# A change to a kernel

A Trainium2 kernel in raw Bass. Each change is traced through the code before it is run; then its result is given, and at the end why.

## The inputs

From the reference program:

~~~python
D_MODEL = 1024
BATCH = 1
SEQ = 1024
DEPTH = 1
N_ATTN_HEADS = 8
HEAD_DIM = 64
ATTN_WIDTH = N_ATTN_HEADS * HEAD_DIM
CONV_GROUPS = 8
CONV_WIDTH = 512
CONV_K = 3
D_FF = 4 * D_MODEL
PLE_DIM = 256
Q_BLOCK = 128
EPS = 1e-6
SPLIT_SIZES = (ATTN_WIDTH, ATTN_WIDTH, ATTN_WIDTH, CONV_WIDTH, CONV_WIDTH, CONV_WIDTH, D_MODEL, D_MODEL)
SPLIT_POINTS = tuple(int(v) for v in np.cumsum(SPLIT_SIZES)[:-1])
D_IN = sum(SPLIT_SIZES)
DEPTH_2 = 2
N_MEM = 256
BLOCK_Q = 128
MIX_WIDTH = D_MODEL
MEM_WIDTH = D_MODEL // 4
MAIN_WIDTH = MIX_WIDTH - MEM_WIDTH
MEM_HEADS = 4
MEM_DIM = MEM_WIDTH // MEM_HEADS
MLA_V = 64
MLA_HEADS = MAIN_WIDTH // MLA_V
MLA_NOPE = 64
MLA_ROPE = 32
MLA_QK = MLA_NOPE + MLA_ROPE
Q_LORA = 384
KV_LORA = 256
ROPE_THETA = 10000.0
MAX_POS_OFFSET = 4096
FOX_DIM = 64
FOX_HEADS = MAIN_WIDTH // FOX_DIM
N_A = (DEPTH_2 + 1) // 2
N_B = DEPTH_2 // 2
A_IN = Q_LORA + KV_LORA + MLA_ROPE + MEM_WIDTH + MIX_WIDTH
_drawn_inputs = setup_inputs
def setup_inputs(seed=0):
    out = dict(first_inputs(seed))
    for name, value in second_inputs(seed + 1).items():
        if name != "x":
            out[name + "_2"] = value
    return out
def setup_inputs(seed=0):
    import zlib
    import numpy as np
    out = dict(_drawn_inputs(seed))
    spreads = {}
    factors = {'g_ple': 8.0,
     'norm_pre_2': 5.145,
     'norm_post_2': 7.744,
     'mem_norm_2': 8.0,
     'q_norm_a_2': 8.0,
     'kv_norm_a_2': 8.0}
    for name, (base, spread) in spreads.items():
        noise = np.random.default_rng([zlib.crc32(name.encode()), seed]).standard_normal(out[name].shape)
        drawn = base * np.exp(spread * noise) if base else spread * noise
        out[name] = __import__('jax').numpy.asarray(drawn.astype(out[name].dtype))
    for name, factor in factors.items():
        out[name] = (out[name] * factor).astype(out[name].dtype)
    return out
~~~

## The kernel

This version passes the check below. Parts that the changes do not touch are left out, as marked.

~~~python
from contextlib import ExitStack
import numpy as np
import concourse.bass as bass
from concourse import mybir
F32 = mybir.dt.float32
F32R = mybir.dt.float32r
I32 = mybir.dt.int32
ALU = mybir.AluOpType
ACT = mybir.ActivationFunctionType
AX = mybir.AxisListType
P = 128
S = 1024
D = 1024
KT = D // P
HALF = 512
N_MEM = 256
EPS = 1e-6
SB_PAIRS = 4
# ... lines 19 to 22 left out
FOX_PAIRS = 6
MAIN_TILES = 6
# ... lines 25 to 29 left out
C_ID, C_ONE, C_TRI, C_REST = 0, 128, 256, 384
C_MASK01, C_CAP, C_NEG = 512, 768, 1024
# ... lines 32 to 34 left out
N_CONST = 1554
# ... lines 36 to 47 left out
class Tally:
    def __init__(self):
        self.counts = {}
    def now(self, what):
        return self.counts.get(what if isinstance(what, str) else id(what), 0)
    def take(self, what, k=1):
        before = self.now(what)
        self.counts[what if isinstance(what, str) else id(what)] = before + k
# ... lines 56 to 62 stand in the diff
    def sem(name):
        return ctx.enter_context(nc.semaphore(name))
    con = sb("con", [P, N_CONST], F32)
    vec = sb("vec", [P, N_VEC], F32)
    tri_r = sb("tri_r", [P, P], F32R)
    rest_r = sb("rest_r", [P, P], F32R)
    id_r = sb("id_r", [P, P], F32R)
    neg_r = sb("neg_r", [P, 2, 256], F32R)
    zero_r = sb("zero_r", [P, P], F32R)
    neg_flat = neg_r[:, :, :].rearrange("p a b -> p (a b)")
# ... lines 73 to 81 left out
    hh = sb("hh", [P, KT, S], F32R)
    hl = sb("hl", [P, KT, S], F32R)
# ... lines 84 to 87 left out
    def at(unit, name, shape, dt, extra=0):
        with ExitStack() as s:
            if unit or extra:
                s.enter_context(nc.sbuf_tensor(name + "_below", [P, unit * UNIT // 4 + extra // 4], F32))
            t = s.enter_context(nc.sbuf_tensor(name, shape, dt))
        return t
    assert region + UNITS * UNIT <= nc.sbuf_usable_end, (region, nc.sbuf_usable_end)
    gate_t = z_t
    ident, ones = con[:, C_ID:C_ID + P], con[:, C_ONE:C_ONE + P]
    x_t = at(0, "x_t", [P, KT, S], F32)
    y_t = at(8, "y_t", [P, KT, S], F32)
# ... lines 99 to 114 stand in the diff
    cv = at(19, "cv", [P, S], F32)
    mix_t = at(16, "mix_t", [P, KT, S], F32)
# ... lines 117 to 126 left out
    km_h = [at(18 + 2 * i, f"km_h{i}", [P, 2, N_MEM], F32R) for i in range(2)]
    km_l = [at(18 + 2 * i, f"km_l{i}", [P, 2, N_MEM], F32R, 2048) for i in range(2)]
# ... lines 129 to 143 left out
    trig = at(18, "trig", [P, S], F32)
# ... lines 145 to 151 stand in the diff
    a_base, a_head, b_all = at(1, "a_base", [P, S], F32), at(2, "a_head", [P, S], F32R), at(3, "b_all", [P, S], F32R)
    fx, fe, fone = at(12, "fx", [P, S], F32), at(13, "fe", [P, S], F32), at(14, "fone", [P, S], F32)
    y_h, y_l = at(0, "y_h", [P, KT, S], F32R), at(8, "y_l", [P, KT, S], F32R)
    gt = [at(16 + i, f"gt{i}", [P, S], F32) for i in range(2)]
    go = [at(22 + i, f"go{i}", [P, S], F32) for i in range(4)]
    ps = ctx.enter_context(nc.psum_tensor("ps", [P, 2, S], F32))
    aux = ctx.enter_context(nc.psum_tensor("aux", [P, 2, HALF], F32))
    ob = ctx.enter_context(nc.psum_tensor("ob", [P, 2, HALF], F32))
    init_in, x_in, p_in, m_in, pos_in, xold_in = map(sem, ("init_in", "x_in", "p_in", "m_in", "pos_in", "xold_in"))
    raw_in, out_in = [sem(f"raw_in{i}") for i in range(2)], [sem(f"out_in{i}") for i in range(4)]
    ot_out, spill_done, end_out = map(sem, ("ot_out", "spill_done", "end_out"))
    w_high, w_split, slab_begun, work_done = map(sem, ("w_high", "w_split", "slab_begun", "work_done"))
    work_free = [sem(f"work_free{i}") for i in range(2)]
    act_end, dve_end, act_chain, dve_chain = map(sem, ("act_end", "dve_end", "act_chain", "dve_chain"))
    const_ready = sem("const_ready")
    high_ready, tile_ready, tile_split = map(sem, ("high_ready", "tile_ready", "tile_split"))
    sq_ready, sq_used, rt_ready, diag_ready = map(sem, ("sq_ready", "sq_used", "rt_ready", "diag_ready"))
    nt_ready, nh_ready, norm_ready = map(sem, ("nt_ready", "nh_ready", "norm_ready"))
    upd_ready, final_ready = map(sem, ("upd_ready", "final_ready"))
# ... lines 171 to 176 stand in the diff
    ahead_ready, fox_ready = map(sem, ("ahead_ready", "fox_ready"))
    gate_out, gate_in = [sem(f"gate_out{i}") for i in range(2)], sem("gate_in")
    block = ctx.enter_context(nc.Block())
    def barrier(eng, t, me):
        eng.drain().then_inc(me, 1)
        n = t.next("end")
# ... lines 183 to 193 stand in the diff
        for n in range(4 * heads + 1):
            h, c = divmod(n, 4)
# ... lines 196 to 199 left out
    MEMORY = ({(1, 0): "q"}, 2)
    LATENT = ({(0, 0): "q", (0, 1): "kv", (0, 2): "vt"}, 1)
    FOX = ({(0, 0): "q", (0, 1): "k", (1, 0): "v", (1, 1): "vt"}, 2)
# ... lines 203 to 205 left out
    def _(sp):
# ... lines 207 to 242 left out
    def _(pe):
        t = Tally()
        def work():
            w = t.take("work")
            if w >= 2:
                pe.wait_ge(work_free[w % 2], w // 2)
            return w, w % 2
        def evacuated(w):
            pe.wait_ge(work_free[w % 2], w // 2 + 1)
# ... lines 252 to 256 left out
        def proj(w, sl, ks, rh, rl, n=S, ready=None):
# ... lines 258 to 269 left out
        def product(ks, rh, rl, n=S, ready=None, sl=None):
            sl = slab() if sl is None else sl
            w, slot = work()
            proj(slot, sl, ks, rh, rl, n, ready)
            return w
        def transposes(src, n):
            w, slot = work()
            for j in range(n):
                m = pe.transpose(ps[:, slot, j * P:(j + 1) * P], src[:, j * P:(j + 1) * P], ident)
            m.then_inc(work_done, 1)
            return w
        def norm_stats(ktiles, n):
# ... lines 282 to 291 left out
            m.then_inc(work_done, 1)
# ... lines 293 to 295 left out
        pe.wait_ge(init_in, 32)
# ... lines 297 to 361 stand in the diff
        for m in range(KT):
# ... lines 363 to 369 stand in the diff
        def from_split(ktiles):
            base = t.take(tile_split, ktiles)
            return lambda i: pe.wait_ge(tile_split, base + i + 1)
        ready = from_split(KT)
# ... lines 374 to 377 left out
        ready = norm_tiles(KT)
# ... lines 379 to 394 left out
        ready = from_split(2)
# ... lines 396 to 404 left out
        ready = norm_tiles(KT)
        for layer in range(2):
# ... lines 407 to 414 left out
        ready = norm_tiles(KT)
        def attend(heads, pieces, project, q_of, k_of, v_of, rows, keys_of, causal, bias=None):
# ... lines 417 to 482 left out
                    project(piece, following)
# ... lines 484 to 490 stand in the diff
            for m in range(KT):
                product(range(KT), hh, hl)
# ... lines 493 to 498 left out
        for _ in range(5):
# ... lines 500 to 516 left out
        for piece in ("q", "kv", "vt"):
# ... lines 518 to 523 left out
        ready = norm_tiles(KT)
        memory_attention(1, ready)
        product(range(KT), hh, hl)
        def fox_piece(piece, pair):
# ... lines 528 to 530 left out
            else:
# ... lines 532 to 538 stand in the diff
        output()
        assert t.now("slab") == TOTAL_SLABS, (t.now("slab"), TOTAL_SLABS)
    vcol = lambda c, rows=slice(0, P): vec[rows, c:c + 1]
    ccol = lambda c, rows=slice(0, P): con[rows, c:c + 1]
    LO, HI = slice(0, 64), slice(64, P)
    @block.scalar
    def _(act):
        t = Tally()
        def work():
            w = t.take("work")
            act.wait_ge(work_done, w + 1)
            return w, w % 2
        def skip(n=1):
            t.take("work", n)
        def evacuated(w):
            act.wait_ge(work_free[w % 2], w // 2 + 1)
        def chain(ins):
            ins.then_inc(act_chain, 1)
            act.wait_ge(act_chain, t.next(act_chain))
        def copy(out_, in_, scale=1.0):
            return act.activation(out_, in_, ACT.Copy, scale=scale)
        def take_out(dst, func=ACT.Copy, n=S, **kw):
            w, slot = work()
            act.activation(dst, ps[:, slot, 0:n], func, **kw).then_inc(work_free[slot], 1)
            return w
        def norm_stats(src, ktiles, n, d, ready=None):
# ... lines 565 to 572 left out
            act.activation(rt[:, 0:n // P], ps[:, slot, 0:n // P], ACT.Sqrt, bias=ccol(C_EPS), scale=1.0 / d).then_inc(rt_ready, 1)
            skip()
        def norm_tiles(ktiles, n, dst):
            for k in range(ktiles):
                act.wait_ge(nt_ready, t.next(nt_ready))
                copy(dst[:, k, :], nt[k % 2][:, 0:n]).then_inc(nh_ready, 1)
# ... lines 579 to 585 stand in the diff
        act.wait_ge(init_in, 32)
        act.wait_ge(x_in, 16 * KT)
# ... lines 588 to 635 stand in the diff
            w = t.take("work")
            evacuated(w)
            copy(c_h[:, j, :], cv[:, :]).then_inc(high_ready, 1)
# ... lines 639 to 695 left out
        for layer in range(2):
# ... lines 697 to 706 left out
        def attend(heads, pieces, project, keys_of, tile_of):
            def turned():
                g = t.take("pt")
                act.wait_ge(pt_done, g + 1)
                copy(pt_h[g % 2][:, :], aux[:, g % 2, :]).then_inc(pth_ready, 1)
            for now, before, piece, following in attention_steps(heads, pieces):
                groups = keys_of(before % 4) // 256 if before is not None else 0
                for i in range(2):
                    if i < groups:
                        turned()
                    if now is not None:
                        keys = keys_of(now % 4)
                        w = t.take("work")
                        j = (2 * now + i) % 4
                        act.wait_ge(nm_ready, t.next(nm_ready))
                        act.activation(prob[now % 2][i][:, 0:keys], ps[:, w % 2, 0:keys], ACT.Exp, bias=nm[:, j:j + 1],
                                       scale=1.0, accum_out=rsum[:, j:j + 1]).then_inc(work_free[w % 2], 1)
                for _ in range(2, groups):
                    turned()
                if before is not None:
                    h, c = divmod(before, 4)
                    rows = (LO, HI)[h % 2]
                    o = t.take("oa")
                    act.wait_ge(oa_done, o + 1)
                    if c == 0 and h % 2 == 0:
                        if t.now(ot_out) > 0:
                            act.wait_ge(ot_out, t.now(ot_out))
                    copy(ot[rows, c * 256:(c + 1) * 256], ob[0:64, o % 2, 0:256]).then_inc(oa_taken, 1)
                    if c == 3 and h % 2 == 1:
                        act.wait_ge(oa_taken, t.now("oa"))
                        act.dma_start(spill_out[tile_of(h // 2)], ot[:, :]).then_inc(ot_out, 16)
                        t.take(ot_out, 16)
# ... lines 739 to 746 stand in the diff
                    act.wait_ge(gate_out[m % 2], 16 * (m // 2))
                w = take_out(gt[m % 2][:, :], ACT.Silu)
                evacuated(w)
                act.dma_start(spill_gate[m], gt[m % 2][:, :]).then_inc(gate_out[m % 2], 16)
# ... lines 751 to 822 left out
        for piece in ("q", "kv", "vt"):
# ... lines 824 to 826 left out
        ready = updated()
# ... lines 828 to 833 left out
        w, slot = work()
        act.preload_act_table_set("natural_log_exp_and_others")
        act.activation(fx[:, :], ps[:, slot, :], ACT.Identity, bias=vcol(V_BF)).then_inc(work_free[slot], 1)
        evacuated(w)
        chain(act.activation(fe[:, :], fx[:, :], ACT.Abs))
        chain(act.activation(fe[:, :], fe[:, :], ACT.Exp, scale=-1.0))
# ... lines 840 to 846 stand in the diff
            elif piece == "v":
                take_out(fvt[:, :])
            else:
                w, slot = work()
                copy(vf[pair % 2][0][:, :, :], ps[:, slot, :].rearrange("p (k f) -> p k f", k=8)).then_inc(high_ready, 1)
        act.wait_ge(fox_ready, 1)
        for piece in ("q", "k", "v", "vt"):
# ... lines 854 to 857 left out
    def _(dve):
        t = Tally()
        def work():
            w = t.take("work")
            dve.wait_ge(work_done, w + 1)
            return w, w % 2
        def skip(n=1):
            t.take("work", n)
        def evacuated(w):
            dve.wait_ge(work_free[w % 2], w // 2 + 1)
# ... lines 868 to 870 left out
        def chain(ins):
            dve.wait_ge(dve_chain, link(ins))
        def low(dst, src, hi):
            return dve.tensor_tensor(dst, src, hi.bitcast(F32), ALU.subtract)
        def low_out(dst, hi, slot_src, slot):
            dve.wait_ge(high_ready, t.next(high_ready))
            low(dst, slot_src, hi).then_inc(work_free[slot], 1)
# ... lines 878 to 909 left out
        def update(ysrc, xsrc, dst, gain, ready=upd_ready):
            w, slot = norm_stats(KT, S)
            before = None
            for k in range(KT + 1):
                if k < KT:
                    now = link(dve.scalar_tensor_tensor(out=ysrc[:, k, :], in0=ysrc[:, k, :], scalar=vcol(gain + k),
                                                        in1=ps[:, slot, :], op0=ALU.mult, op1=ALU.mult))
                if k > 0:
                    dve.wait_ge(dve_chain, before)
                    dve.tensor_tensor(dst[:, k - 1, :], xsrc[:, k - 1, :], ysrc[:, k - 1, :], ALU.add).then_inc(ready, 1)
                before = now
            dve.drain().then_inc(work_free[slot], 1)
        def zero_pads(pads):
            for q in pads:
# ... lines 924 to 930 stand in the diff
                i = dve.scalar_tensor_tensor(out=q_low[rows, h, :], in0=ps[rows, slot, :], scalar=SCALE_64,
                                             in1=q_high[rows, h, :].bitcast(F32), op0=ALU.mult, op1=ALU.subtract)
            i.then_inc(work_free[slot], 1)
        dve.wait_ge(init_in, 32)
        for dst, c in ((tri_r, C_TRI), (rest_r, C_REST), (id_r, C_ID)):
# ... lines 936 to 1001 stand in the diff
            w2, slot = work()
            evacuated(w)
            dve.tensor_tensor(cu[:, 2:2 + S], ps[:, slot, :], cc[:, :], ALU.mult).then_inc(work_free[slot], 1)
# ... lines 1005 to 1068 left out
        for layer in range(2):
# ... lines 1070 to 1079 left out
        def attend(heads, pieces, project, keys_of, forget=False):
# ... lines 1081 to 1101 left out
            for now, before, piece, following in attention_steps(heads, pieces):
# ... lines 1103 to 1114 left out
                    if i + 2 < groups:
                        turned()
# ... lines 1117 to 1124 stand in the diff
            if not gates_here:
                dve.wait_ge(gate_in, 16)
# ... lines 1127 to 1140 left out
        def rope(slot, dst):
            chain(dve.tensor_tensor(dst[64:96, :], ps[64:96, slot, :], trig[64:96, :], ALU.mult))
# ... lines 1143 to 1149 stand in the diff
        a0, a1, a2 = (a[HI, :] for a in ang)
        chain(dve.tensor_copy(a0, posi[HI, :]))
# ... lines 1152 to 1157 left out
        c1 = 6.28125
# ... lines 1159 to 1167 left out
        w, slot = work()
# ... lines 1169 to 1192 left out
        for piece in ("q", "kv", "vt"):
            latent_piece(piece, 0)
        attend(MLA_HEADS, LATENT, latent_piece, lambda c: (c + 1) * 256)
# ... lines 1196 to 1202 stand in the diff
        dve.wait_ge(ln_ready, t.next(ln_ready))
        chain(dve.scalar_tensor_tensor(out=fe[:, :], in0=fx[:, :], scalar=0.0, in1=fe[:, :], op0=ALU.min, op1=ALU.subtract))
        chain(dve.tensor_tensor_scan(out=fx[:, :], data0=fone[:, :], data1=fe[:, :], initial=0.0, op0=ALU.mult, op1=ALU.add))
        chain(dve.tensor_copy(b_all[:, :], fx[:, :]))
        chain(dve.tensor_copy(a_base[0:32, :], b_all[0:32, :].bitcast(F32)))
        chain(dve.tensor_tensor(a_base[32:64, :], fx[32:64, :], b_all[32:64, :].bitcast(F32), ALU.subtract))
# ... lines 1209 to 1220 stand in the diff
            elif piece == "v":
                skip()
# ... lines 1223 to 1226 left out
        for piece in ("q", "k", "v", "vt"):
# ... lines 1228 to 1236 left out
    for at, a, b in cols:
# ... lines 1238 to 1243 left out
    for pair in range(SB_PAIRS):
# ... lines 1245 to 1261 left out
    for layer in range(2):
# ... lines 1263 to 1274 left out
    for pair in range(FOX_PAIRS):
# ... lines 1276 to 1281 left out
    for at, g in gains:
# ... lines 1283 to 1291 left out
    before = i[:, None] < i[None, :]
# ... lines 1293 to 1311 left out
def kernel(**inputs):
# ... lines 1313 to 1315 left out
    arrays = {
# ... lines 1317 to 1327 left out
        "pos": np.ascontiguousarray(a["positions_2"][0]),
    }
# ... lines 1330 to 1335 stand in the diff
    program(nc, *args)
    r = run_bass_kernel_spmd(nc, [arrays], core_ids=[0])
    return np.ascontiguousarray(r.results[0]["out_t"].T)[None]
~~~

## The check

Each version is built for the chip and then run in the instruction-level simulator with its race detector on. The run must end, and the outputs must be finite and agree with the reference within bounds. A version can fail by a data race, a semaphore race, a deadlock, NaN or inf, wrong values, a read of memory that it has not written, or a refusal by the build. The simulator fills memory that was never written with NaN and refuses most reads of bytes that still belong to an earlier tile.

## Change 1, to the kernel above

~~~diff
--- before.py
+++ after.py
@@ -56,7 +56,7 @@
         return before
     def next(self, what, k=1):
         return self.take(what, k) + k
-def program(nc, wall, vecs, consts, xt, pt, memt, pos, spill_x, spill_out, spill_gate, out):
+def program(nc, wall, vecs, consts, xt, pt, memt, pos, spill_x, spill_o, spill_out, spill_gate, out):
     ctx = ExitStack()
     def sb(name, shape, dt):
         return ctx.enter_context(nc.sbuf_tensor(name, shape, dt))
@@ -99,16 +99,20 @@
     sq = [at(22 + i, f"sq{i}", [P, S], F32) for i in range(2)]
     nt = [at(24 + i, f"nt{i}", [P, S], F32) for i in range(2)]
     acc = at(26, "acc", [P, S], F32)
+    pads = [(at(8 + 4 * i, f"qp_h{i}", [P, 2, S], F32R), at(10 + 4 * i, f"qp_l{i}", [P, 2, S], F32R)) for i in range(2)]
+    ks = [(at(2 + 2 * i, f"k_h{i}", [P, S], F32R), at(3 + 2 * i, f"k_l{i}", [P, S], F32R)) for i in range(2)]
+    vs = [(at(u, f"v_h{u}", [P, 8, P], F32R), at(u + 1, f"v_l{u}", [P, 8, P], F32R)) for u in (6, 16)]
+    vts = [at(u, f"vt{u}", [P, S], F32) for u in (6, 16)]
+    op_h, op_l = at(0, "op_h", [P, S], F32R), at(1, "op_l", [P, S], F32R)
+    op_out = at(0, "op_out", [P, 2, S], F32)
+    zb = [at(18 + i, f"zb{i}", [P, 2, HALF], F32) for i in range(3)]
+    pw_l = [at(18 + i, f"pw_l{i}", [P, 2, HALF], F32R) for i in range(3)]
+    eb = [at(21 + i, f"eb{i}", [P, 2, HALF], F32) for i in range(3)]
+    sp_l = [at(21 + i, f"sp_l{i}", [P, 2, HALF], F32R) for i in range(3)]
+    sp_h = [at(24 + i, f"sp_h{i}", [P, 2, HALF], F32R) for i in range(2)]
+    pw_h = at(26, "pw_h", [P, 2, HALF], F32R)
     o_h, o_l = at(0, "o_h", [P, 4, S], F32R), at(4, "o_l", [P, 4, S], F32R)
-    qp_h, qp_l = at(8, "qp_h", [P, 2, S], F32R), at(10, "qp_l", [P, 2, S], F32R)
-    k_h, k_l = at(12, "k_h", [P, S], F32R), at(13, "k_l", [P, S], F32R)
-    vp_h, vp_l = at(14, "vp_h", [P, 2, 8, P], F32R), at(16, "vp_l", [P, 2, 8, P], F32R)
-    zb = [at(18 + i, f"zb{i}", [P, 2, HALF], F32) for i in range(2)]
-    eb = at(20, "eb", [P, 2, HALF], F32)
-    vt = at(20, "vt", [P, S], F32)
-    sp_h = [at(21 + i, f"sp_h{i}", [P, 2, HALF], F32R) for i in range(2)]
-    sp_l = [at(23 + i, f"sp_l{i}", [P, 2, HALF], F32R) for i in range(2)]
-    pw_h, pw_l = at(25, "pw_h", [P, 2, HALF], F32R), at(26, "pw_l", [P, 2, HALF], F32R)
+    o_all = at(0, "o_all", [P, 2, 4, S], F32)
     c_h, c_l = at(8, "c_h", [P, 4, S], F32R), at(12, "c_l", [P, 4, S], F32R)
     cc = at(16, "cc", [P, S], F32)
     cu = at(17, "cu", [P, 2 + S], F32)
@@ -145,7 +149,6 @@
     qf = at(19, "qf", [P, S], F32)
     ang = [at(22 + i, f"ang{i}", [P, S], F32) for i in range(3)]
     posi = at(25, "posi", [P, S], I32)
-    qf_pad = ((qp_h, qp_l), (at(12, "qp2_h", [P, 2, S], F32R), at(14, "qp2_l", [P, 2, S], F32R)))
     kf = [(at(4 + 2 * i, f"kf_h{i}", [P, S], F32R), at(5 + 2 * i, f"kf_l{i}", [P, S], F32R)) for i in range(2)]
     vf = [(at(18 + 2 * i, f"vf_h{i}", [P, 8, P], F32R), at(19 + 2 * i, f"vf_l{i}", [P, 8, P], F32R)) for i in range(2)]
     fvt = at(0, "fvt", [P, S], F32)
@@ -171,6 +174,8 @@
     ln_ready, sp_ready, sph_ready, spl_ready = map(sem, ("ln_ready", "sp_ready", "sph_ready", "spl_ready"))
     tri_done, d_ready, pwh_ready, pwl_ready = map(sem, ("tri_done", "d_ready", "pwh_ready", "pwl_ready"))
     av_done, oh_ready, o_ready = map(sem, ("av_done", "oh_ready", "o_ready"))
+    abs_ready, ea_ready, pw_ready, rest_done = map(sem, ("abs_ready", "ea_ready", "pw_ready", "rest_done"))
+    op_left, o_in = map(sem, ("op_left", "o_in"))
     nm_ready, p_ready, pn_ready, pt_done = map(sem, ("nm_ready", "p_ready", "pn_ready", "pt_done"))
     pth_ready, ptl_ready, oa_done, oa_taken = map(sem, ("pth_ready", "ptl_ready", "oa_done", "oa_taken"))
     table_ready, sin_ready, qn_ready, rope_ready = map(sem, ("table_ready", "sin_ready", "qn_ready", "rope_ready"))
@@ -183,11 +188,32 @@
         eng.wait_ge(act_end, n)
         eng.wait_ge(dve_end, n)
     SB_UNITS = []
-    for chunk in range(2):
-        for kb in range(4 * chunk + 3, -1, -1):
-            first = min(max(kb * P - chunk * HALF, 0), HALF - 256)
-            SB_UNITS.append((chunk, kb, first, HALF - first))
+    for pair in range(SB_PAIRS):
+        for chunk in range(2):
+            for kb in range(4 * chunk + 3, -1, -1):
+                first = min(max(kb * P - chunk * HALF, 0), HALF - 256)
+                SB_UNITS.append((pair, chunk, kb, first, HALF - first))
     NU = len(SB_UNITS)
+    SB_PIECES = {2: "q", 4: "k", 6: "v", 8: "vt"}
+    def sb_piece(step):
+        if 0 <= step < NU:
+            pair, u = divmod(step, NU // SB_PAIRS)
+            if u in SB_PIECES and pair + 1 < SB_PAIRS:
+                return SB_PIECES[u], pair + 1
+        return None, None
+    def sb_works(t):
+        w, z_work, piece_work = t.now("work"), {0: t.now("work")}, {}
+        for step in range(NU + 3):
+            if step + 1 < NU:
+                w += 1
+                z_work[step + 1] = w
+            if sb_piece(step)[0]:
+                w += 1
+                piece_work[step] = w
+        z_work["end"] = w + 1
+        return z_work, piece_work
+    def first_of_chunk(u):
+        return SB_UNITS[u][2] == 4 * SB_UNITS[u][1] + 3
     def attention_steps(heads, pieces):
         table, group = pieces
         steps = []
@@ -297,65 +323,75 @@
         norm_stats(KT, S)
         ready = norm_tiles(KT)
         pe.wait_ge(const_ready, 1)
-        for pair in range(SB_PAIRS):
-            for _ in range(2):
-                product(range(KT), hh, hl, ready=ready)
-                ready = None
-            w = product(range(KT), hh, hl)
-            evacuated(w)
-            w = transposes(vt, 8)
-            evacuated(w)
-            def z_unit(u):
-                chunk, kb, first, n = SB_UNITS[u]
-                w, slot = work()
-                for h in range(2):
-                    for j, (l, r) in enumerate(((k_h, qp_h), (k_l, qp_h), (k_h, qp_l))):
-                        q0 = chunk * HALF + first
-                        m = pe.matmul(ps[:, slot, h * HALF:h * HALF + n], l[:, kb * P:(kb + 1) * P],
-                                      r[:, h, q0:q0 + n], start=(j == 0), stop=(j == 2))
-                m.then_inc(work_done, 1)
-            def suffix(u, tri):
-                chunk, kb, first, n = SB_UNITS[u]
-                for h in range(2):
-                    for r in (sp_h[u % 2], sp_l[u % 2]):
-                        m = pe.matmul(aux[:, h, first:first + n], tri[:, :], r[:, h, 0:n],
-                                      start=False, stop=True, skip_group_check=True)
-                return m
-            def clear_sums():
-                for h in range(2):
-                    pe.matmul(aux[:, h, :], zero_r[:, :], neg_flat, start=True, stop=True, skip_group_check=True)
-            def av(u):
-                chunk, kb, first, n = SB_UNITS[u]
-                pe.wait_ge(pwl_ready, t.next(pwl_ready))
-                o = t.o_chunk % 2
-                if kb == 4 * chunk + 3:
-                    if t.o_chunk >= 2:
-                        pe.wait_ge(o_ready, t.o_chunk - 1)
-                    pe.matmul(ob[:, o, :], zero_r[:, :], neg_flat, start=True, stop=True, skip_group_check=True)
-                for h in range(2):
-                    for l, r in ((vp_h, pw_h), (vp_l, pw_h), (vp_h, pw_l)):
-                        m = pe.matmul(ob[:, o, first:first + n], l[:, h, kb, :], r[:, h, 0:n],
-                                      start=False, stop=True, skip_group_check=True)
-                m.then_inc(av_done, 1)
-                if kb == 0:
-                    t.o_chunk += 1
-            if pair == 0:
-                t.o_chunk = 0
-            z_unit(0)
-            for u in range(NU + 1):
-                if u + 1 < NU:
-                    z_unit(u + 1)
-                if u > 0:
-                    pe.wait_ge(d_ready, t.next(d_ready))
-                if u < NU:
-                    if SB_UNITS[u][1] == 4 * SB_UNITS[u][0] + 3:
-                        clear_sums()
-                    else:
-                        suffix(u - 1, rest_r)
-                    pe.wait_ge(spl_ready, t.next(spl_ready))
-                    suffix(u, tri_r).then_inc(tri_done, 1)
-                if u > 0:
-                    av(u - 1)
+        made = {}
+        def sb_project(piece, pair):
+            if piece == "vt":
+                evacuated(made["v", pair])
+                made[piece, pair] = transposes(vts[pair % 2], 8)
+            else:
+                made[piece, pair] = product(range(KT), hh, hl, ready=ready if (piece, pair) == ("q", 0) else None)
+        def logits(u):
+            pair, chunk, kb, first, n = SB_UNITS[u]
+            if u % (NU // SB_PAIRS) == 0:
+                evacuated(made["q", pair])
+                evacuated(made["k", pair])
+            w, slot = work()
+            k, q = ks[pair % 2], pads[pair % 2]
+            for h in range(2):
+                for j, (a, b) in enumerate(((0, 0), (1, 0), (0, 1))):
+                    q0 = chunk * HALF + first
+                    m = pe.matmul(ps[:, slot, h * HALF:h * HALF + n], k[a][:, kb * P:(kb + 1) * P],
+                                  q[b][:, h, q0:q0 + n], start=(j == 0), stop=(j == 2))
+            m.then_inc(work_done, 1)
+        def suffix(u, tri):
+            first, n = SB_UNITS[u][3:]
+            for h in range(2):
+                for r in (sp_h[u % 2], sp_l[u % 3]):
+                    m = pe.matmul(aux[:, h, first:first + n], tri[:, :], r[:, h, 0:n],
+                                  start=False, stop=True, skip_group_check=True)
+            return m
+        def clear(banks):
+            for h in range(2):
+                m = pe.matmul(banks[:, h, :], zero_r[:, :], neg_flat, start=True, stop=True, skip_group_check=True)
+            return m
+        def av(u):
+            pair, chunk, kb, first, n = SB_UNITS[u]
+            pe.wait_ge(pwl_ready, u + 1)
+            if first_of_chunk(u):
+                if t.now("chunks") > 0:
+                    pe.wait_ge(o_ready, t.now("chunks"))
+                t.take("chunks")
+                if chunk == 0:
+                    evacuated(made["vt", pair])
+                clear(ob)
+            v = vs[pair % 2]
+            for h in range(2):
+                for a, r in ((0, pw_h), (1, pw_h), (0, pw_l[u % 3])):
+                    m = pe.matmul(ob[0:64, h, first:first + n], v[a][:, kb, h * 64:(h + 1) * 64], r[:, h, 0:n],
+                                  start=False, stop=True, skip_group_check=True)
+            m.then_inc(av_done, 1)
+        for piece in ("q", "k", "v", "vt"):
+            sb_project(piece, 0)
+        logits(0)
+        clear(aux)
+        for step in range(NU + 3):
+            if step >= 3:
+                av(step - 3)
+            if step + 1 < NU:
+                logits(step + 1)
+            if 2 <= step < NU + 1:
+                u = step - 2
+                pe.wait_ge(d_ready, u + 1)
+                if first_of_chunk(u + 1):
+                    clear(aux).then_inc(rest_done, 1)
+                else:
+                    suffix(u, rest_r).then_inc(rest_done, 1)
+            if 1 <= step <= NU:
+                pe.wait_ge(spl_ready, step)
+                suffix(step - 1, tri_r).then_inc(tri_done, 1)
+            piece, pair = sb_piece(step)
+            if piece:
+                sb_project(piece, pair)
         for j in range(CONV_TILES):
             for _ in range(3):
                 product(range(KT), hh, hl)
@@ -363,7 +399,7 @@
             product(range(KT), hh, hl)
             product(range(KT), hh, hl)
             sl = slab()
-            product(range(4), o_h, o_l, sl=sl, ready=(lambda i: pe.wait_ge(o_ready, 2 * SB_PAIRS)) if m == 0 else None)
+            product(range(4), o_h, o_l, sl=sl, ready=(lambda i: pe.wait_ge(o_in, 16)) if m == 0 else None)
             product(range(4, 8), c_h, c_l, sl=sl,
                     ready=(lambda i: pe.wait_ge(tile_split, CONV_TILES)) if m == 0 else None)
         t.take(tile_split, CONV_TILES)
@@ -484,7 +520,7 @@
         def memory_attention(layer, ready):
             product(range(KT), hh, hl, ready=ready)
             attend(4, MEMORY, lambda piece, pair: product(range(KT), hh, hl),
-                   lambda h: [q[:, h % 2, :] for q in qf_pad[h // 2]], lambda h: (km_h[layer][:, h // 2, :], km_l[layer][:, h // 2, :]),
+                   lambda h: [q[:, h % 2, :] for q in pads[h // 2]], lambda h: (km_h[layer][:, h // 2, :], km_l[layer][:, h // 2, :]),
                    lambda h, kb: (vm_h[layer][:, kb, h * 64:h * 64 + 64], vm_l[layer][:, kb, h * 64:h * 64 + 64]),
                    P, lambda c: N_MEM, False)
         def gates():
@@ -532,7 +568,7 @@
                 state[piece] = product(range(KT), hh, hl)
         for piece in ("q", "k", "v", "vt"):
             fox_piece(piece, 0)
-        attend(2 * FOX_PAIRS, FOX, fox_piece, lambda h: [q[:, h % 2, :] for q in qf_pad[h // 2 % 2]], lambda h: kf[h // 2 % 2],
+        attend(2 * FOX_PAIRS, FOX, fox_piece, lambda h: [q[:, h % 2, :] for q in pads[h // 2 % 2]], lambda h: kf[h // 2 % 2],
                lambda h, kb: [v[:, kb, h % 2 * 64:h % 2 * 64 + 64] for v in vf[h // 2 % 2]],
                P, lambda c: (c + 1) * 256, True, (a_head, b_all))
         gates()
@@ -579,7 +615,7 @@
         def updated():
             base = t.take(upd_ready, KT)
             return lambda i: act.wait_ge(upd_ready, base + i + 1)
-        def q_pair(q=qp_h):
+        def q_pair(q):
             w, slot = work()
             copy(q[LO, 0, :], ps[LO, slot, :], SCALE_64)
             copy(q[HI, 1, :], ps[HI, slot, :], SCALE_64).then_inc(high_ready, 1)
@@ -588,48 +624,73 @@
         norm_stats(x_t, KT, S, D)
         norm_tiles(KT, S, hh)
         act.preload_act_table_set("natural_log_exp_and_others")
-        for pair in range(SB_PAIRS):
-            q_pair()
-            w, slot = work()
-            copy(k_h[:, :], ps[:, slot, :]).then_inc(high_ready, 1)
-            take_out(vt[:, :])
-            w, slot = work()
-            tiles = ps[:, slot, :].rearrange("p (k f) -> p k f", k=8)
-            copy(vp_h[:, 0, :, 0:64], tiles[:, :, 0:64])
-            copy(vp_h[:, 1, :, 64:P], tiles[:, :, 64:P]).then_inc(high_ready, 1)
-            d_base, spl_base, av_base = t.take(d_ready, NU), t.take(spl_ready, NU), t.take(av_done, NU)
-            for u in range(NU + 2):
-                if u < NU:
-                    n = SB_UNITS[u][3]
-                    w = t.take("work")
-                    evacuated(w)
-                    if spl_base + u > 0:
-                        act.wait_ge(spl_ready, spl_base + u)
-                    z, e = zb[u % 2][:, :, 0:n], eb[:, :, 0:n]
-                    chain(act.activation(e, z, ACT.Abs))
-                    chain(act.activation(e, e, ACT.Exp, scale=-1.0))
-                if 0 < u <= NU:
-                    nb = SB_UNITS[u - 1][3]
-                    zp = zb[(u - 1) % 2][:, :, 0:nb]
-                    act.wait_ge(d_ready, d_base + u)
-                    act.activation(zp, zp, ACT.Exp).then_inc(act_chain, 1)
-                    exp_done = t.next(act_chain)
-                if u < NU:
-                    act.activation(e, e, ACT.Ln, bias=ccol(C_ONE), scale=1.0).then_inc(ln_ready, 1)
-                if 0 < u <= NU:
-                    act.wait_ge(act_chain, exp_done)
-                    if av_base + u > 1:
-                        act.wait_ge(av_done, av_base + u - 1)
-                    copy(pw_h[:, :, 0:nb], zp).then_inc(pwh_ready, 1)
-                if u < NU:
-                    act.wait_ge(sp_ready, t.next(sp_ready))
-                    copy(sp_h[u % 2][:, :, 0:n], e).then_inc(sph_ready, 1)
-                if u >= 2 and SB_UNITS[u - 2][1] == 0:
-                    o = t.take("o_chunk")
-                    if av_base + u > 1:
-                        act.wait_ge(av_done, av_base + u - 1)
-                    c = SB_UNITS[u - 2][0]
-                    copy(o_h[:, pair, c * HALF:(c + 1) * HALF], ob[:, o % 2, :]).then_inc(oh_ready, 1)
+        def sb_take(piece, pair):
+            if piece == "q":
+                q_pair(pads[pair % 2][0])
+            elif piece == "k":
+                w, slot = work()
+                copy(ks[pair % 2][0][:, :], ps[:, slot, :]).then_inc(high_ready, 1)
+            elif piece == "v":
+                take_out(vts[pair % 2][:, :])
+            else:
+                w, slot = work()
+                copy(vs[pair % 2][0][:, :, :], ps[:, slot, :].rearrange("p (k f) -> p k f", k=8)).then_inc(high_ready, 1)
+        for piece in ("q", "k", "v", "vt"):
+            sb_take(piece, 0)
+        z_work, piece_work = sb_works(t)
+        for step in range(NU + 4):
+            a, m, b = step, step - 1, step - 2
+            if a < NU:
+                n = SB_UNITS[a][4]
+                w = z_work[a]
+                act.wait_ge(work_done, w + 1)
+                if a >= 3:
+                    act.wait_ge(rest_done, a - 2)
+                e = eb[a % 3][:, :, 0:n]
+                zsrc = ps[:, w % 2, :].rearrange("p (h q) -> p h q", h=2)
+                act.activation(e, zsrc[:, :, 0:n], ACT.Abs).then_inc(abs_ready, 1)
+            if 0 <= b < NU:
+                zb_n = zb[b % 3][:, :, 0:SB_UNITS[b][4]]
+                act.wait_ge(d_ready, b + 1)
+                act.activation(zb_n, zb_n, ACT.Exp).then_inc(pw_ready, 1)
+            if a < NU:
+                act.wait_ge(abs_ready, a + 1)
+                act.activation(e, e, ACT.Exp, scale=-1.0).then_inc(ea_ready, 1)
+            if 0 <= m < NU:
+                nm_ = SB_UNITS[m][4]
+                act.wait_ge(sp_ready, m + 1)
+                if m >= 2:
+                    act.wait_ge(rest_done, m - 1)
+                copy(sp_h[m % 2][:, :, 0:nm_], eb[m % 3][:, :, 0:nm_]).then_inc(sph_ready, 1)
+            if 0 <= b < NU:
+                act.wait_ge(pw_ready, b + 1)
+                if b >= 1:
+                    act.wait_ge(av_done, b)
+                copy(pw_h[:, :, 0:SB_UNITS[b][4]], zb_n).then_inc(pwh_ready, 1)
+            if a < NU:
+                act.wait_ge(ea_ready, a + 1)
+                act.activation(e, e, ACT.Ln, bias=ccol(C_ONE), scale=1.0).then_inc(ln_ready, 1)
+            done = step - 3
+            if 0 <= done < NU and SB_UNITS[done][2] == 0:
+                pair, chunk = SB_UNITS[done][0:2]
+                act.wait_ge(av_done, done + 1)
+                if chunk == 0 and pair > 0:
+                    act.wait_ge(op_left, 16 * pair)
+                cols = slice(chunk * HALF, (chunk + 1) * HALF)
+                copy(op_h[LO, cols], ob[0:64, 0, :])
+                copy(op_h[HI, cols], ob[0:64, 1, :]).then_inc(oh_ready, 1)
+            sent = step - 4
+            if 0 <= sent < NU and SB_UNITS[sent][1:3] == (1, 0):
+                pair = SB_UNITS[sent][0]
+                act.wait_ge(o_ready, 2 * pair + 2)
+                act.dma_start(spill_o[pair], op_out[:, :, :]).then_inc(op_left, 16)
+            piece, pair = sb_piece(step - 1)
+            if piece:
+                t.take("work", piece_work[step - 1] - t.now("work"))
+                sb_take(piece, pair)
+        t.take("work", z_work["end"] - t.now("work"))
+        act.wait_ge(op_left, 16 * SB_PAIRS)
+        act.dma_start(o_all[:, :, :, :], spill_o.rearrange("k p a s -> p a k s")).then_inc(o_in, 16)
         for j in range(CONV_TILES):
             take_out(cc[:, :])
             skip()
@@ -739,8 +800,8 @@
                 if piece:
                     project(piece, following)
         def memory_attention():
-            q_pair(qf_pad[0][0])
-            attend(4, MEMORY, lambda piece, pair: q_pair(qf_pad[pair][0]), lambda c: N_MEM, lambda pair: MAIN_TILES + pair)
+            q_pair(pads[0][0])
+            attend(4, MEMORY, lambda piece, pair: q_pair(pads[pair][0]), lambda c: N_MEM, lambda pair: MAIN_TILES + pair)
         def gates_to_dram():
             for m in range(KT):
                 if m >= 2:
@@ -840,7 +901,7 @@
         act.activation(fe[:, :], fe[:, :], ACT.Ln, bias=ccol(C_ONE), scale=1.0).then_inc(ln_ready, 1)
         def fox_piece(piece, pair):
             if piece == "q":
-                q_pair(qf_pad[pair % 2][0])
+                q_pair(pads[pair % 2][0])
             elif piece == "k":
                 w, slot = work()
                 copy(kf[pair % 2][0][:, :], ps[:, slot, :]).then_inc(high_ready, 1)
@@ -924,7 +985,7 @@
                 dve.memset(q[HI, 0, :].bitcast(F32), 0.0)
                 i = dve.memset(q[LO, 1, :].bitcast(F32), 0.0)
             return i
-        def q_pair(q_high=qp_h, q_low=qp_l):
+        def q_pair(q_high, q_low):
             w, slot = work()
             dve.wait_ge(high_ready, t.next(high_ready))
             for h, rows in ((0, LO), (1, HI)):
@@ -936,66 +997,77 @@
             dve.tensor_copy(dst[:, :], con[:, c:c + P])
         dve.tensor_copy(neg_flat, con[:, C_NEG:C_NEG + 512])
         dve.memset(zero_r[:, :].bitcast(F32), 0.0)
-        dve.memset(vp_h[:, 0, :, 64:P].bitcast(F32), 0.0)
-        dve.memset(vp_h[:, 1, :, 0:64].bitcast(F32), 0.0)
-        dve.memset(vp_l[:, 0, :, 64:P].bitcast(F32), 0.0)
-        dve.memset(vp_l[:, 1, :, 0:64].bitcast(F32), 0.0)
-        zero_pads((qp_h, qp_l)).then_inc(const_ready, 1)
+        zero_pads(pads[0] + pads[1]).then_inc(const_ready, 1)
         dve.wait_ge(x_in, 16 * KT)
         norm(x_t, KT, S, V_PRE, hh, hl)
-        for pair in range(SB_PAIRS):
-            q_pair()
-            w, slot = work()
-            low_out(k_l[:, :], k_h[:, :], ps[:, slot, :], slot)
-            skip()
-            w, slot = work()
-            dve.wait_ge(high_ready, t.next(high_ready))
-            tiles = ps[:, slot, :].rearrange("p (k f) -> p k f", k=8)
-            dve.tensor_tensor(vp_l[:, 0, :, 0:64], tiles[:, :, 0:64], vp_h[:, 0, :, 0:64].bitcast(F32), ALU.subtract)
-            low(vp_l[:, 1, :, 64:P], tiles[:, :, 64:P], vp_h[:, 1, :, 64:P]).then_inc(work_free[slot], 1)
-            pwl_base = t.take(pwl_ready, NU)
-            for u in range(NU + 2):
-                if 0 < u <= NU:
-                    chunk, kb, first, nb = SB_UNITS[u - 1]
-                    z = zb[(u - 1) % 2]
-                    dve.wait_ge(tri_done, t.next(tri_done))
-                    d = dve.tensor_tensor(z[:, :, 0:nb], z[:, :, 0:nb], aux[:, :, first:first + nb], ALU.subtract)
-                    if kb >= 4 * chunk:
-                        chain(d)
-                        a, b = (0, 256) if kb == 4 * chunk + 3 else (0, P)
-                        for h in range(2):
-                            d = dve.tensor_tensor(z[:, h, a:b], z[:, h, a:b], con[:, C_CAP + 256 - b:C_CAP + 256], ALU.min)
-                    d.then_inc(d_ready, 1)
-                if u < NU:
-                    chunk, kb, first, n = SB_UNITS[u]
-                    w, slot = work()
-                    z, e = zb[u % 2], eb
-                    if pwl_base + u > 1:
-                        dve.wait_ge(pwl_ready, pwl_base + u - 1)
-                    zsrc = ps[:, slot, :].rearrange("p (h q) -> p h q", h=2)
-                    dve.tensor_copy(z[:, :, 0:n], zsrc[:, :, 0:n]).then_inc(work_free[slot], 1)
-                    evacuated(w)
-                    dve.wait_ge(ln_ready, t.next(ln_ready))
-                    i = dve.scalar_tensor_tensor(out=e[:, :, 0:n], in0=z[:, :, 0:n], scalar=0.0, in1=e[:, :, 0:n],
-                                                 op0=ALU.max, op1=ALU.add)
-                    if kb >= 4 * chunk:
-                        chain(i)
-                        b = 256 if kb == 4 * chunk + 3 else P
-                        for h in range(2):
-                            i = dve.tensor_tensor(e[:, h, 0:b], e[:, h, 0:b], con[:, C_MASK01 + 256 - b:C_MASK01 + 256], ALU.mult)
-                    i.then_inc(sp_ready, 1)
-                if 0 < u <= NU:
-                    dve.wait_ge(pwh_ready, t.next(pwh_ready))
-                    low(pw_l[:, :, 0:nb], zb[(u - 1) % 2][:, :, 0:nb], pw_h[:, :, 0:nb]).then_inc(pwl_ready, 1)
-                if u < NU:
-                    dve.wait_ge(sph_ready, t.next(sph_ready))
-                    low(sp_l[u % 2][:, :, 0:n], e[:, :, 0:n], sp_h[u % 2][:, :, 0:n]).then_inc(spl_ready, 1)
-                if u >= 2 and SB_UNITS[u - 2][1] == 0:
-                    o = t.take("o_chunk")
-                    c = SB_UNITS[u - 2][0]
-                    dve.wait_ge(oh_ready, t.next(oh_ready))
-                    cols = slice(c * HALF, (c + 1) * HALF)
-                    low(o_l[:, pair, cols], ob[:, o % 2, :], o_h[:, pair, cols]).then_inc(o_ready, 1)
+        def sb_take(piece, pair):
+            if piece == "q":
+                q_pair(*pads[pair % 2])
+            elif piece == "k":
+                w, slot = work()
+                low_out(ks[pair % 2][1][:, :], ks[pair % 2][0][:, :], ps[:, slot, :], slot)
+            elif piece == "v":
+                skip()
+            else:
+                w, slot = work()
+                low_out(vs[pair % 2][1][:, :, :], vs[pair % 2][0][:, :, :],
+                        ps[:, slot, :].rearrange("p (k f) -> p k f", k=8), slot)
+        for piece in ("q", "k", "v", "vt"):
+            sb_take(piece, 0)
+        z_work, piece_work = sb_works(t)
+        for step in range(NU + 4):
+            a, m, b = step, step - 1, step - 2
+            if 0 <= b < NU:
+                pair, chunk, kb, first, n = SB_UNITS[b]
+                z = zb[b % 3]
+                dve.wait_ge(tri_done, b + 1)
+                d = dve.tensor_tensor(z[:, :, 0:n], z[:, :, 0:n], aux[:, :, first:first + n], ALU.subtract)
+                if kb >= 4 * chunk:
+                    chain(d)
+                    c0, c1 = (0, 256) if kb == 4 * chunk + 3 else (0, P)
+                    cap = con[:, C_CAP + 256 - c1:C_CAP + 256].unsqueeze(1).broadcast_to([P, 2, c1])
+                    d = dve.tensor_tensor(z[:, :, c0:c1], z[:, :, c0:c1], cap, ALU.min)
+                d.then_inc(d_ready, 1)
+            if 0 <= m < NU:
+                pair, chunk, kb, first, n = SB_UNITS[m]
+                z, e = zb[m % 3], eb[m % 3]
+                evacuated(z_work[m])
+                dve.wait_ge(ln_ready, m + 1)
+                i = dve.scalar_tensor_tensor(out=e[:, :, 0:n], in0=z[:, :, 0:n], scalar=0.0, in1=e[:, :, 0:n],
+                                             op0=ALU.max, op1=ALU.add)
+                if kb >= 4 * chunk:
+                    chain(i)
+                    c1 = 256 if kb == 4 * chunk + 3 else P
+                    mask = con[:, C_MASK01 + 256 - c1:C_MASK01 + 256].unsqueeze(1).broadcast_to([P, 2, c1])
+                    i = dve.tensor_tensor(e[:, :, 0:c1], e[:, :, 0:c1], mask, ALU.mult)
+                i.then_inc(sp_ready, 1)
+            if a < NU:
+                n, w = SB_UNITS[a][4], z_work[a]
+                dve.wait_ge(abs_ready, a + 1)
+                if a >= 3:
+                    dve.wait_ge(av_done, a - 2)
+                zsrc = ps[:, w % 2, :].rearrange("p (h q) -> p h q", h=2)
+                dve.tensor_copy(zb[a % 3][:, :, 0:n], zsrc[:, :, 0:n]).then_inc(work_free[w % 2], 1)
+            if 0 <= m < NU:
+                n = SB_UNITS[m][4]
+                dve.wait_ge(sph_ready, m + 1)
+                low(sp_l[m % 3][:, :, 0:n], eb[m % 3][:, :, 0:n], sp_h[m % 2][:, :, 0:n]).then_inc(spl_ready, 1)
+            if 0 <= b < NU:
+                n = SB_UNITS[b][4]
+                dve.wait_ge(pwh_ready, b + 1)
+                low(pw_l[b % 3][:, :, 0:n], zb[b % 3][:, :, 0:n], pw_h[:, :, 0:n]).then_inc(pwl_ready, 1)
+            done = step - 3
+            if 0 <= done < NU and SB_UNITS[done][2] == 0:
+                chunk = SB_UNITS[done][1]
+                dve.wait_ge(oh_ready, t.next(oh_ready))
+                cols = slice(chunk * HALF, (chunk + 1) * HALF)
+                low(op_l[LO, cols], ob[0:64, 0, :], op_h[LO, cols])
+                low(op_l[HI, cols], ob[0:64, 1, :], op_h[HI, cols]).then_inc(o_ready, 1)
+            piece, pair = sb_piece(step - 1)
+            if piece:
+                t.take("work", piece_work[step - 1] - t.now("work"))
+                sb_take(piece, pair)
+        t.take("work", z_work["end"] - t.now("work"))
         chain(dve.memset(cu[:, 0:2], 0.0))
         for j in range(CONV_TILES):
             w = t.take("work")
@@ -1117,8 +1189,8 @@
                 if piece:
                     project(piece, following)
         def memory_attention():
-            q_pair(*qf_pad[0])
-            attend(4, MEMORY, lambda piece, pair: q_pair(*qf_pad[pair]), lambda c: N_MEM)
+            q_pair(*pads[0])
+            attend(4, MEMORY, lambda piece, pair: q_pair(*pads[pair]), lambda c: N_MEM)
         def gates_and_output(gain, ready, gates_here):
             barrier(dve, t, dve_end)
             n_out = t.take("out_use", KT) // 4
@@ -1143,7 +1215,7 @@
             chain(dve.tensor_tensor(ps[64:96, slot, :], ps[96:P, slot, :], trig[96:P, :], ALU.mult))
             return dve.tensor_tensor(dst[64:96, :], ps[64:96, slot, :], dst[64:96, :], ALU.add)
         barrier(dve, t, dve_end)
-        zero_pads(qf_pad[0] + qf_pad[1])
+        zero_pads(pads[0] + pads[1])
         memory_attention()
         barrier(dve, t, dve_end)
         dve.wait_ge(pos_in, 16)
@@ -1196,7 +1268,7 @@
         gates_and_output(V_POST2, upd_ready, False)
         norm(x_t, KT, S, V_PRE2 + 8, hh, hl)
         barrier(dve, t, dve_end)
-        zero_pads(qf_pad[0] + qf_pad[1])
+        zero_pads(pads[0] + pads[1])
         memory_attention()
         w = t.take("work")
         chain(dve.memset(fone[:, :], 1.0))
@@ -1209,12 +1281,12 @@
         chain(dve.memset(a_base[HI, :], -1.0))
         chain(dve.tensor_tensor(b_all[96:P, :], fx[96:P, :], b_all[96:P, :].bitcast(F32), ALU.subtract))
         dve.memset(b_all[LO, :].bitcast(F32), 1.0)
-        chain(dve.memset(qf_pad[1][0][HI, 0, :].bitcast(F32), 0.0))
-        chain(dve.memset(qf_pad[1][0][LO, 1, :].bitcast(F32), 0.0))
-        dve.memset(qf_pad[1][1][HI, 0, :].bitcast(F32), 0.0).then_inc(fox_ready, 1)
+        chain(dve.memset(pads[1][0][HI, 0, :].bitcast(F32), 0.0))
+        chain(dve.memset(pads[1][0][LO, 1, :].bitcast(F32), 0.0))
+        dve.memset(pads[1][1][HI, 0, :].bitcast(F32), 0.0).then_inc(fox_ready, 1)
         def fox_piece(piece, pair):
             if piece == "q":
-                q_pair(*qf_pad[pair % 2])
+                q_pair(*pads[pair % 2])
             elif piece == "k":
                 w, slot = work()
                 low_out(kf[pair % 2][1][:, :], kf[pair % 2][0][:, :], ps[:, slot, :], slot)
@@ -1330,6 +1402,7 @@
     nc = bacc.Bacc("TRN2", target_bir_lowering=False, num_devices=1)
     args = [nc.dram_tensor(n, v.shape, mybir.dt.from_np(v.dtype), kind="ExternalInput").ap() for n, v in arrays.items()]
     args.append(nc.dram_tensor("spill_x", [P, KT, S], F32).ap())
+    args.append(nc.dram_tensor("spill_o", [SB_PAIRS, P, 2, S], F32).ap())
     args.append(nc.dram_tensor("spill_out", [KT, P, S], F32).ap())
     args.append(nc.dram_tensor("spill_gate", [KT, P, S], F32).ap())
     args.append(nc.dram_tensor("out_t", [D, S], F32, kind="ExternalOutput").ap())
~~~

### Trace

1. Hunks in order:
   - `program` gains `spill_o`.
   - Buffers: two `pads` at units 8 to 15, `ks` at 2 to 5, `vs`/`vts` at 6 and 16, `op_h`/`op_l`/`op_out` at 0 and 1, three `zb`/`pw_l` at 18 to 20, three `eb`/`sp_l` at 21 to 23, `sp_h` at 24 and 25, `pw_h` at 26, `o_all` over 0 to 7. `qf_pad` goes.
   - Semaphores: `abs_ready`, `ea_ready`, `pw_ready`, `rest_done`, `op_left`, `o_in`.
   - Schedule: `SB_UNITS` spans all pairs; `sb_piece`, `sb_works`, `first_of_chunk` are new.
   - PE: one loop over units, `ob[0:64, h]` per head; the output product waits on `o_in`.
   - ACT and DVE: loops rewritten with absolute wait values; outputs travel through `spill_o`.
   - Renames to `pads`; one DRAM tensor is added.

2. Work numbering. Each pair has 4 + 8 = 12 units, so NU = 48. PE issues logits(0), then per step logits(step+1), then a piece. `sb_works` gives `z_work[0]` = now, step 0 gives now+1, step 2 gives logits(3) = now+3 and then "q" = now+4. PE takes the same order. `t.take("work", piece_work[step - 1] - t.now("work"))` lands on the piece's number, and "end" is one past the last. ACT and DVE agree; "v" is a `skip` on DVE. This closes.

3. Does a double buffer get overwritten early? Pair 2's "v" is projected at step 18 into `vts[0]`, unit 6. Its last reader is av(11) at step 14, earlier on PE. The Trainium skill's TensorE page says matmuls complete in program order, so the product's `work_done` covers av(11). For `ks[0]`, logits(11) issues at step 10 and the next "k" is at step 16. `pads[0]` is replaced from step 14. These close.

4. Rotation of `eb`/`sp_l` and `zb`/`pw_l`. At a = 3 ACT writes `eb[0]` after `rest_done` >= 1, posted after suffix(0, rest), which follows suffix(0, tri) on PE. DVE writes `zb[0]` after `av_done` >= 1, so `pw_l[0]` has been read. At a = 47 the waits are 45 and 45. `sp_h[m % 2]` at m = 2 waits `rest_done` >= 1. `pw_h` waits `av_done` >= b. These close.

5. Can the engines wait in a ring? At step 0, ACT posts Abs, Exp and Ln for unit 0 and DVE copies z. At step 1, ACT posts `abs_ready` 2 and then waits `sp_ready` 1; DVE needs only `ln_ready` 1 and the evacuation of unit 0. PE's step 1 waits `spl_ready` 1, which DVE posts after `sph_ready` 1. At step 2, DVE needs `tri_done` 1, then PE needs `d_ready` 1. In the tail PE runs av(47) at step 50, and ACT's `done` = 47 falls at step 50 with `av_done` 48. No ring.

6. PSUM. Inside the step loop `aux` is cleared only after `d_ready`, so DVE has read it. At a chunk start `ob` is cleared after `o_ready` reaches the number of earlier chunks, which DVE posts after reading `ob`; ACT's copies precede through `oh_ready`. DVE's copy out of `ps` waits `abs_ready`, so its `work_free` increment also covers ACT's read. This closes.

7. Output path. ACT waits `op_left` 16 * pair before rewriting `op_h` at chunk 0, and DVE's `op_l` follows `oh_ready`. The store waits `o_ready` 2 * pair + 2. After 64 on `op_left`, the load fills `o_all` with "p a k s": a = 0 is `o_h` and a = 1 is `o_l`. It overwrites `ks` and `vs[0]`, whose last readers precede `av_done` 48, already awaited by ACT. `cu` overlaps `v_l16`; DVE's last `oh_ready` wait follows that same `av_done`. This closes.

8. Operands. The broadcast cap and mask are stride-0 reads on VectorE. `ob[0:64]` to HI rows resembles the existing `ot[rows]` copy. `low(op_l[HI...])` has one PSUM and one SBUF input, so the quadrant rule of two SBUF inputs is not engaged. The pads' zero halves are written before `const_ready`.

9. The removed blocks held counter bookkeeping too. Old DVE: `dve.wait_ge(ln_ready, t.next(ln_ready))` ran once per unit, advancing DVE's Tally by 48. New DVE: `dve.wait_ge(ln_ready, m + 1)`, which does not touch the Tally. ACT still increments `ln_ready` 48 times. Does any later code use that Tally? Yes, in the Fox section: `dve.wait_ge(ln_ready, t.next(ln_ready))`. No printed line takes `ln_ready` in between. `t.next` now returns 1 rather than 49. DVE already awaited 48, so this wait passes at once.

10. What does that wait guard? ACT writes `fx` with Identity, then `fe` by Abs, Exp and finally `Ln ... .then_inc(ln_ready, 1)`, which makes 49. DVE's next instruction is a `scalar_tensor_tensor` reading `fx` and `fe` and writing `fe`. Could another line order the pair? The seven DVE lines before the wait are all in the diff: `gates_and_output`, `norm`, `barrier`, `zero_pads`, `memory_attention`, `w = t.take("work")`, `chain(dve.memset(fone...))`. The barrier precedes ACT's writes. `memory_attention` synchronises on attention semaphores, earlier on ACT than the Identity. `t.take("work")` emits no wait, and `chain(dve.memset(fone...))` waits only on DVE's own `dve_chain`. Nothing orders DVE after ACT's Ln.

11. Do other moved counters matter? `oh_ready` and `high_ready` still use `t.next`. `d_ready`, `spl_ready`, `pwl_ready`, `av_done`, `tri_done`, `pwh_ready`, `sph_ready` and `sp_ready` show no later printed use. Only `ln_ready` is left behind.

12. Weighing: the attention rewrite closes where traced. The stale Fox wait at 1 against a semaphore already at 48 leaves ACT's writes of `fx` and `fe` unordered with DVE's read and write on every schedule. The race detector should report this before any wrong value is compared. The increments all come from ACT in order, so a data race fits better than a semaphore race. Forecast: failure by data race.

Verdict before the run: it fails with a data race (chance of passing: 4 in 100).

### Result

The version read memory that it had not written, or went out of bounds.

~~~text
RuntimeError: Attempt to read data for sbuf tensor op_out (id: 71) accessed memory that's potentially conflicting with
  - op_h (line 92, 
~~~

## Trying a fix

The message, cut after `op_h (line 92,`, refuses a read of `op_out` (id 71) because its bytes belong to `op_h`. Both start at unit 0: ACT writes `op_h`, DVE `op_l`, and `act.dma_start(spill_o[pair], op_out[:, :, :])` reads them under a third name that nothing wrote. Step 7 passed this store. This repair reads through the names that were written, so two stores, each 16 on `op_left`. The same slip waits in `o_all`: the DMA writes it while PE reads `o_h` and `o_l`, so two loads through those names and 32 on `o_in`. Float32 bitcasts keep the DMAs from casting. Step 9's separate fault, DVE's `ln_ready` count left at 0 instead of 48, needs `t.take(ln_ready, NU)`.

~~~diff
--- before.py
+++ after.py
@@ -105,5 +105,4 @@
     vts = [at(u, f"vt{u}", [P, S], F32) for u in (6, 16)]
     op_h, op_l = at(0, "op_h", [P, S], F32R), at(1, "op_l", [P, S], F32R)
-    op_out = at(0, "op_out", [P, 2, S], F32)
     zb = [at(18 + i, f"zb{i}", [P, 2, HALF], F32) for i in range(3)]
     pw_l = [at(18 + i, f"pw_l{i}", [P, 2, HALF], F32R) for i in range(3)]
@@ -113,5 +112,4 @@
     pw_h = at(26, "pw_h", [P, 2, HALF], F32R)
     o_h, o_l = at(0, "o_h", [P, 4, S], F32R), at(4, "o_l", [P, 4, S], F32R)
-    o_all = at(0, "o_all", [P, 2, 4, S], F32)
     c_h, c_l = at(8, "c_h", [P, 4, S], F32R), at(12, "c_l", [P, 4, S], F32R)
     cc = at(16, "cc", [P, S], F32)
@@ -400,5 +398,5 @@
             product(range(KT), hh, hl)
             sl = slab()
-            product(range(4), o_h, o_l, sl=sl, ready=(lambda i: pe.wait_ge(o_in, 16)) if m == 0 else None)
+            product(range(4), o_h, o_l, sl=sl, ready=(lambda i: pe.wait_ge(o_in, 32)) if m == 0 else None)
             product(range(4, 8), c_h, c_l, sl=sl,
                     ready=(lambda i: pe.wait_ge(tile_split, CONV_TILES)) if m == 0 else None)
@@ -676,5 +674,5 @@
                 act.wait_ge(av_done, done + 1)
                 if chunk == 0 and pair > 0:
-                    act.wait_ge(op_left, 16 * pair)
+                    act.wait_ge(op_left, 32 * pair)
                 cols = slice(chunk * HALF, (chunk + 1) * HALF)
                 copy(op_h[LO, cols], ob[0:64, 0, :])
@@ -684,5 +682,6 @@
                 pair = SB_UNITS[sent][0]
                 act.wait_ge(o_ready, 2 * pair + 2)
-                act.dma_start(spill_o[pair], op_out[:, :, :]).then_inc(op_left, 16)
+                for a_, part in enumerate((op_h, op_l)):
+                    act.dma_start(spill_o[pair, :, a_, :], part[:, :].bitcast(F32)).then_inc(op_left, 16)
             piece, pair = sb_piece(step - 1)
             if piece:
@@ -690,6 +689,8 @@
                 sb_take(piece, pair)
         t.take("work", z_work["end"] - t.now("work"))
-        act.wait_ge(op_left, 16 * SB_PAIRS)
-        act.dma_start(o_all[:, :, :, :], spill_o.rearrange("k p a s -> p a k s")).then_inc(o_in, 16)
+        act.wait_ge(op_left, 32 * SB_PAIRS)
+        spilled = spill_o.rearrange("k p a s -> p a k s")
+        for a_, part in enumerate((o_h, o_l)):
+            act.dma_start(part[:, :, :].bitcast(F32), spilled[:, a_, :, :]).then_inc(o_in, 16)
         for j in range(CONV_TILES):
             take_out(cc[:, :])
@@ -1069,4 +1070,5 @@
                 sb_take(piece, pair)
         t.take("work", z_work["end"] - t.now("work"))
+        t.take(ln_ready, NU)
         chain(dve.memset(cu[:, 0:2], 0.0))
         for j in range(CONV_TILES):
~~~

Each region is now written and read under one name. `op_left` reaches 32 per pair and 128 in all, `o_in` reaches 32, and every wait names the full total, so shared semaphores leave no partial count. With 48 restored, the Fox wait asks for 49, after ACT's last Ln. Risks are a refusal of the bitcast DMA views and a fault in pairs 1 to 3 or later that the early stop hid. The closed orderings make a pass more likely than not. Chance of passing: 77 in 100.

The patched version passed the check.

The pass confirms that stores and loads through the names the engines use satisfy the check, and shows nothing further wrong there; the patched version was not run on a chip. The patch cures the fault for the check and keeps the whole rewrite, giving up only the single transfer each way: one store per pair and the one load become two each. The spill hunks move the same bytes to the same places as before, so for a chip they mend nothing; the `ln_ready` hunk alone changes an ordering that a chip would meet. No run tested the `ln_ready` hunk alone, so the need for it rests on steps 9 and 10, and its counts of 0, 48 and 49 also assume that no left-out line raises or takes `ln_ready`.

## Why change 1 failed

The check's rule decides this: the simulator "refuses most reads of bytes that still belong to an earlier tile". A second tensor laid over written bytes does not take them over until something writes through it. Before the change ACT wrote `o_h`, DVE wrote `o_l` and PE read those same two tensors, with no trip through DRAM.

The second fault's rule: a wait for at least a count does not order the waiter after a later increment if earlier increments already satisfy it, so a relative count must also be advanced past waits that are written with absolute numbers.

On a chip. Only the checker objects to this; by the code and the pages no harm to the result on a chip follows (not run).

The trace in hindsight. Step 7 went wrong. It checked the order of the store and closed on "The store waits `o_ready` 2 * pair + 2", without asking under which name the bytes had been written. It passed `o_all` in the same way, mapping "a = 0 is `o_h` and a = 1 is `o_l`" by address alone.

Steps 9 and 10 found a separate fault, the Fox wait left at 1. The patched version removes it by advancing DVE's count by `NU`, so the wait asks for 49, the count that step 10 formed. Whether that race would have been reported was not run. Step 12 ranked it first, although pair 0's store, at step 15 of the attention loop, comes long before the Fox section.

To carry over. When a change lays a new tensor over existing ones, check for each read, by a DMA or an engine, that the bytes were last written under the name that reads them; a correct semaphore order does not satisfy this simulator.
